# A change to a kernel

A Trainium2 kernel in Tile for eight cores. Each change is traced through the code before it is run; then its result is given, and at the end why.

## The inputs

From the reference program:

~~~python
D_MODEL = 1024
BATCH = 1
SEQ = 128
DEPTH = 1
DEC_BATCH = 1
DEC_SEQ = 512
PAST_LEN = 128
GRID_W = 64
EPS = 1e-6
POOL_WIDTH = 256
POOL_GROUPS = 4
POOL_WINDOWS = (2, 4, 8, 16)
HYENA_WIDTH = 256
HYENA_BANDS = 16
HYENA_EMB = 1 + 2 * HYENA_BANDS
HYENA_FFN = 64
SCONV_WIDTH = 256
NA_HEADS = 8
NA_HEAD_DIM = 64
NA_WIDTH = NA_HEADS * NA_HEAD_DIM
NA_ROWS = 8
NA_COLS = 16
QBLK_COLS = 16
KBLK_COLS = 32
CTX_QBLK = 128
N_BRANCH = 4
IN_WIDTH = POOL_WIDTH + 3 * HYENA_WIDTH + 3 * SCONV_WIDTH + 3 * NA_WIDTH
MOE_GROUPS = 4
MOE_EXPERTS_PER_GROUP = 8
MOE_TOP_K = 2
MOE_D_FF = 256
kernel_name = 'hybrid_dit_step'
~~~

The reference program's inputs, by name, type and shape, before any split over the cores:

~~~text
x_prompt: bfloat16 [1, 128, 1024]
x_sample: bfloat16 [1, 512, 1024]
cache_k: bfloat16 [1, 1, 128, 8, 64]
cache_v: bfloat16 [1, 1, 128, 8, 64]
c: bfloat16 [1, 1024]
c_ctx: bfloat16 [1024]
w_ada: bfloat16 [1, 1024, 6144]
b_ada: bfloat16 [1, 6144]
norm_mix: bfloat16 [1, 1024]
w_in: bfloat16 [1, 1024, 3328]
w_gate: bfloat16 [1, 1024, 4096]
b_gate: bfloat16 [1, 4096]
pool_w: bfloat16 [1, 4, 64, 64]
pool_scale: bfloat16 [1, 256]
hyena_conv: bfloat16 [1, 3, 768]
hyena_f1: bfloat16 [1, 33, 64]
hyena_fb1: bfloat16 [1, 64]
hyena_f2: bfloat16 [1, 64, 64]
hyena_fb2: bfloat16 [1, 64]
hyena_f3: bfloat16 [1, 64, 256]
hyena_freq: bfloat16 [1, 64]
hyena_decay: bfloat16 [1, 256]
hyena_bias: bfloat16 [1, 256]
sconv_w: bfloat16 [1, 3, 256]
na_rpb: bfloat16 [1, 8, 15, 31]
w_br_a: bfloat16 [1, 256, 1024]
w_br_b: bfloat16 [1, 256, 1024]
w_br_c: bfloat16 [1, 256, 1024]
w_br_d: bfloat16 [1, 512, 1024]
w_out: bfloat16 [1, 1024, 1024]
norm_ffn: bfloat16 [1, 1024]
w_route_group: bfloat16 [1, 1024, 4]
b_route_group: bfloat16 [1, 4]
w_route_exp: bfloat16 [1, 4, 1024, 8]
b_route_exp: bfloat16 [1, 4, 8]
w_e_gate: bfloat16 [1, 4, 8, 1024, 256]
w_e_up: bfloat16 [1, 4, 8, 1024, 256]
w_e_down: bfloat16 [1, 4, 8, 256, 1024]
norm_final: bfloat16 [1024]
~~~

## The kernel

This version passes the check below. Parts that the changes do not touch are left out, as marked.

~~~python
import numpy as np
import ml_dtypes
from concourse import mybir, bass
BF = mybir.dt.bfloat16
F32 = mybir.dt.float32
I32 = mybir.dt.int32
AF = mybir.ActivationFunctionType
ALU = mybir.AluOpType
AX = mybir.AxisListType
ALLC = ("core_a", "core_b", "hbm")
GRP = [list(range(8))]
EPS = 1e-6
NTOK = 640
SHIFTS = (0, -8, -8, -16)
def input_shard_spec():
    return {
        "cache_k": (None, None, None, ALLC, None),
        "cache_v": (None, None, None, ALLC, None),
        "na_rpb": (None, ALLC, None, None),
        "pool_w": (None, ("core_a", "core_b"), None, "hbm"),
        "pool_scale": (None, ALLC),
        "hyena_f3": (None, None, ALLC),
        "hyena_decay": (None, ALLC),
        "hyena_bias": (None, ALLC),
        "sconv_w": (None, None, ALLC),
        "w_br_a": (None, None, ALLC),
        "w_br_b": (None, None, ALLC),
        "w_br_c": (None, None, ALLC),
        "w_br_d": (None, None, ALLC),
        "w_e_gate": (None, ("core_a", "core_b"), "hbm", None, None),
        "w_e_up": (None, ("core_a", "core_b"), "hbm", None, None),
        "w_e_down": (None, ("core_a", "core_b"), "hbm", None, None),
    }
def _bf(a):
    return np.ascontiguousarray(a).astype(ml_dtypes.bfloat16)
def _dft(L):
    n = 3 * L // 2
    half = n // 2
    k = np.arange(half) + 0.5
    t = np.arange(L)
    ang = 2 * np.pi * np.outer(t, k) / n
    fwd = np.concatenate([np.cos(ang), np.sin(ang)], axis=1)
    ang2 = 2 * np.pi * np.outer(k, t + L // 2) / n
    inv = np.concatenate([np.cos(ang2), np.sin(ang2)], axis=0) * (2.0 / n)
    return fwd, inv
def _ztab(L):
    t = np.arange(L, dtype=np.float64)
    w = (2.0 * np.pi / L) * t
    bands = np.linspace(1e-4, 15, 16)
    return np.concatenate([(t / (L - 1))[:, None], np.cos(w[:, None] * bands), -np.sin(w[:, None] * bands)], axis=-1)
def _consts():
    c = {}
    ident = np.eye(128)
    tri = np.zeros((128, 80))
    for p in range(80):
        tri[:p, p] = 1.0
    ones = np.ones((128, 128))
    iota = np.tile(np.arange(128)[None, :], (128, 1))
    fold = np.zeros((128, 144))
    fold[np.arange(128), 64 + np.arange(128) % 16] = 1.0
    c["misc"] = _bf(np.concatenate([ident, tri, ones, iota, fold], axis=1))
    fs, gs = _dft(512)
    fp, gpp = _dft(128)
    c["fs"] = _bf(fs.reshape(4, 128, 768).transpose(1, 0, 2).reshape(128, -1))
    c["gs"] = _bf(gs.reshape(6, 128, 512).transpose(1, 0, 2).reshape(128, -1))
    gpt = np.zeros((128, 2, 128))
    gpt[:96] = gpp.reshape(2, 96, 128).transpose(1, 0, 2)
    c["fgp"] = _bf(np.concatenate([fp, gpt.reshape(128, 256)], axis=1))
    c["zt"] = np.ascontiguousarray(np.concatenate([_ztab(128), _ztab(512)], axis=0).T).astype(np.float32)
    dist = np.zeros((128, 5))
    dist[:, 0] = -np.abs(np.arange(128) - 64) / 64.0
    for j in range(4):
        dist[:, 1 + j] = -np.abs(np.arange(128) + 128 * j - 256) / 256.0
    f32c = np.zeros((128, 8))
    f32c[:, 0:5] = dist
    f32c[:, 5] = 640 + np.arange(128)
    f32c[:, 6] = -0.5
    f32c[:, 7] = -640 - np.arange(128)
    c["f32c"] = f32c.astype(np.float32)
    mask = np.zeros((16, 8, 4, 8, 32), np.float32)
    for n in range(4):
        kcs = 16 * n + SHIFTS[n]
        for i in range(16):
            qc = 16 * n + i
            ws = min(max(qc - 8, 0), 48)
            for j in range(32):
                kc = kcs + j
                if not (ws <= kc < ws + 16):
                    mask[i, :, n, :, j] = -1e30
    c["mask"] = _bf(mask.reshape(128, 1024))
    pa = np.zeros((4, 128, 11, 128))
    for g, win in enumerate((2, 4, 8, 16)):
        def amat(L):
            t = np.arange(L)
            lo = np.clip(t - win // 2, 0, L)
            hi = np.clip(t - win // 2 + win, 0, L)
            a = np.zeros((L, L))
            for x in range(L):
                a[lo[x]:hi[x], x] = 1.0 / (hi[x] - lo[x])
                a[x, x] -= 1.0
            return a
        pa[g, :, 0] = amat(128)
        a = amat(512)
        b = 1
        for j in range(4):
            for k in (j - 1, j, j + 1):
                if 0 <= k < 4:
                    pa[g, :, b] = a[k * 128:(k + 1) * 128, j * 128:(j + 1) * 128]
                    b += 1
    c["pool"] = _bf(pa.reshape(4, 128, 11 * 128))
    vals = np.zeros((80, 8, 4, 5))
    for r in range(8):
        vals[:, r, :, 0] = 80 * r
    vals[:, :, :, 1] = np.arange(80)[:, None, None]
    vals[:, :, :, 4] = 1.0
    c["vals"] = _bf(vals.reshape(80, 160))
    return c
def kernel(tc, ins, outs):
    nc = tc.nc
    sp, ac, gp, ve, pe = nc.sync, nc.scalar, nc.gpsimd, nc.vector, nc.tensor
    C = {k: nc.inline_tensor(v, name="cst_" + k).ap() for k, v in _consts().items()}
    def I(name):
        a = ins[name]
        return a.ap() if hasattr(a, "ap") and callable(a.ap) else a[:]
    pid = nc.sync.partition_id()
    with tc.sbuf_pool(name="sb", bufs=1) as sb, tc.sbuf_pool(name="wk", bufs=2) as wk, \
            tc.psum_pool(name="psa", bufs=4) as psa, tc.psum_pool(name="pst", bufs=2) as pst, \
            tc.psum_pool(name="pss", bufs=2) as pss:
        _body(tc, nc, ins, outs, C, pid, sb, wk, psa, pst, pss)
def _body(tc, nc, ins, outs, C, pid, sb, wk, psa, pst, pss):
    sp, ac, gp, ve, pe = nc.sync, nc.scalar, nc.gpsimd, nc.vector, nc.tensor
    ds = bass.ds
    TAGS = {"wo": "b1", "yx": "b1", "yfa": "b1", "junk2": "b12", "xg2": "b11", "xn2": "b7", "xgt2": "b12", "xgt3": "b13", "xt": "b2", "wgu2": "b2", "hT": "b3", "sel": "b3", "x2": "b11", "wcat": "b16", "wed2": "b16", "x1": "hn0", "kva": "zt", "wad2": "b4", "adb": "b4",
            "ht0": "ht", "ht1": "ht", "hct": "ht", "hr0": "hr", "hr1": "hr", "zt1": "hr", "yt": "hn0", "fs": "b5", "yda": "b5", "weu3": "b5",
            "gs": "b6", "wed3": "b6", "wgt": "b7", "weg3": "b7", "mask": "b8", "h2": "b8", "dhi": "b9", "zrow": "b9",
            "wad1": "b10", "G2": "b10", "y3a": "b11", "prod": "b12", "yf": "b12", "gt": "b13", "mo": "b13",
            "s3": "b14", "nlb": "b9", "hn0": "hn0", "poolc": "b15"}
    def T(shape, dt, name):
        return sb.tile(shape, dt, name=name, tag=TAGS.get(name, name))
    def W(shape, dt, tag, bufs=None):
        return wk.tile(shape, dt, name=tag, tag=tag) if bufs is None else wk.tile(shape, dt, name=tag, tag=tag, bufs=bufs)
    def PA():
        return psa.tile([128, 512], F32, name="pa", tag="pa")
    def PT():
        return pst.tile([128, 1024], BF, name="pt", tag="pt")
    def PS():
        return pss.tile([128, 512], F32, name="psm", tag="psm")
    def act(out, in_, func, **kw):
        return ac.activation(out, in_, func, **kw)
    gate_i = [0]
    def after(ap):
        g = nc.dram_tensor(f"gate{gate_i[0]}", [1, 1], ap.dtype)
        gate_i[0] += 1
        sp.dma_start(out=g.ap(), in_=ap)
    crow = T([26, 128], BF, "crow")
    frow = T([3, 64], BF, "frow")
    misc = T([128, 608], BF, "misc")
    ident = misc[:, 0:128]
    tri = misc[0:80, 128:208]
    ones = misc[:, 208:336]
    iota = misc[:, 336:464]
    fold = misc[:, 464:608]
    wad1 = T([128, 8, 256], BF, "wad1")
    wada = ins["w_ada"][0].rearrange("(k p) e -> p k e", p=128)
    xt = T([128, 5, 1024], BF, "xt")
    xs = ins["x_sample"][0].rearrange("(r c) d -> c r d", c=64)
    f32c = T([128, 8], F32, "f32c")
    win = ins["w_in"][0].rearrange("(k p) e -> p k e", p=128)
    wcat = T([128, 8, 448], BF, "wcat")
    w0, w1, w2, w3 = wcat[:, :, 0:128], wcat[:, :, 128:256], wcat[:, :, 256:352], wcat[:, :, 352:448]
    grp = pid // 2
    prow = T([16, 128], BF, "prow")
    zt = T([33, 640], F32, "zt")
    hf1 = T([33, 64], BF, "hf1")
    hf2 = T([64, 64], BF, "hf2")
    hf3 = T([64, 32], BF, "hf3")
    dec = T([128, 32], BF, "dec")
    wad2 = T([128, 8, 512], BF, "wad2")
    bad2 = T([8, 128], BF, "bad2")
    identf = T([128, 128], F32, "identf")
    rpad = T([16, 64], BF, "rpad")
    rpd = nc.dram_tensor("rpd", [18, 64], BF)
    bias = T([128, 4, 256], BF, "bias")
    mask = T([128, 4, 256], BF, "mask")
    rpe = nc.dram_tensor("rpe", [3, 16, 15, 32], BF)
    ckd = T([128, 128], BF, "ckd")
    cv = T([128, 64], BF, "cv")
    fs = T([128, 4, 768], BF, "fs")
    fgp = T([128, 448], BF, "fgp")
    poolc = T([128, 11, 128], BF, "poolc")
    poolw = T([128, 32], BF, "poolw")
    wgt = T([128, 8, 4, 128], BF, "wgt")
    wgs = ins["w_gate"][0].rearrange("(k p) (b c) -> p k b c", p=128, b=4)
    gs = T([128, 6, 512], BF, "gs")
    hp = T([96, 644], BF, "hp")
    zc = T([32, 644], BF, "zc")
    def bcast(out_ap, in_ap, **kw):
        with tc.collective(replica_groups=GRP, shared_outs=[out_ap], sems=1) as cc:
            (r,) = cc.sems
            inc = cc.remote_dma_broadcast_einops(out_ap, in_ap, remote_sem=r, **kw)
            cc.wait_inc(r, inc, acquire=[out_ap])
    def warm(n):
        pw = PA()
        for i in range(n):
            pe.matmul(pw[:], lhsT=ident, rhs=xt[:, 1, 0:512], start=True, stop=True)
    E = mybir.EngineType
    man = tc.manual_schedule(engines={E.SP, E.PE, E.Activation, E.DVE, E.Pool})
    man.__enter__()
    ve.memset(prow[:], 0.0)
    ac.dma_start(out=crow[0:8, :], in_=ins["c"][0].rearrange("(k p) -> k p", p=128))
    ac.dma_start(out=crow[8:16, :], in_=ins["c_ctx"].ap().rearrange("(k p) -> k p", p=128))
    ac.dma_start(out=crow[18:26, :], in_=ins["norm_mix"][0].rearrange("(k p) -> k p", p=128))
    gp.memset(rpad[:], 0.0)
    gp.dma_start(out=rpad[0:15, 16:47], in_=ins["na_rpb"][0, 0])
    gp.dma_start(out=frow[0:1, :], in_=ins["hyena_freq"].ap())
    gp.dma_start(out=frow[1:2, :], in_=ins["hyena_fb1"].ap())
    gp.dma_start(out=frow[2:3, :], in_=ins["hyena_fb2"].ap())
    gp.dma_start(out=hf1[:], in_=ins["hyena_f1"][0])
    gp.dma_start(out=f32c[:], in_=C["f32c"])
    gp.dma_start(out=rpd[1:17, :], in_=rpad[:])
    gp.dma_start(out=hf2[:], in_=ins["hyena_f2"][0])
    gp.dma_start(out=hf3[:], in_=ins["hyena_f3"][0])
    gp.dma_start(out=dec[:], in_=ins["hyena_decay"][0].partition_broadcast(128))
    sp.dma_start(out=misc[:], in_=C["misc"])
    for j in range(4):
        sp.dma_start(out=xt[:, 1 + j, :], in_=xs[16 * j:16 * j + 16])
    sp.dma_start(out=xt[:, 0, :], in_=ins["x_prompt"][0])
    sp.dma_start(out=crow[16:18, :], in_=ins["b_ada"][0][ds(pid * 256, 256)].rearrange("(j p) -> j p", p=128))
    sp.dma_start(out=wad1[:], in_=wada[:, :, ds(pid * 256, 256)])
    sp.dma_start(out=zt[:], in_=C["zt"])
    sp.dma_start(out=w0[:, :, 0:64], in_=win[:, :, ds(pid * 64 + 1792, 64)])
    sp.dma_start(out=w0[:, :, 64:128], in_=win[:, :, ds(pid * 64 + 2304, 64)])
    MAGIC = 12582912.0
    sil = T([16, 128], BF, "sil")
    act(sil[:], crow[0:16, :], AF.Silu)
    ss = T([128, 6], F32, "ss")
    ve.memset(ss[:, 5:6], 0.0)
    junk = T([128, 1024], BF, "junk")
    junk2 = T([128, 1024], BF, "junk2")
    for j in (1, 3, 0):
        act(junk[:], xt[:, j, :], AF.Square, accum_out=ss[:, j:j + 1])
    pt = PT()
    pe.transpose(pt[:, 0:16], sil[:], ident[0:16, 0:16])
    pe.transpose(pt[:, 16:42], crow[:], ident[0:26, 0:26])
    scT = T([128, 16], BF, "scT")
    prA = T([128, 16], F32, "prA")
    ve.scalar_tensor_tensor(out=junk2[:], in0=xt[:, 2, :], scalar=1.0, in1=xt[:, 2, :], op0=ALU.mult, op1=ALU.mult, accum_out=ss[:, 2:3])
    ve.tensor_copy(out=scT[:], in_=pt[:, 0:16])
    ve.tensor_copy(out=prA[:, 0:10], in_=pt[:, 32:42])
    scv = scT[:].rearrange("p (m k) -> p k m", m=2)
    ve.scalar_tensor_tensor(out=junk2[:], in0=xt[:, 4, :], scalar=1.0, in1=xt[:, 4, :], op0=ALU.mult, op1=ALU.mult, accum_out=ss[:, 4:5])
    pt = PT()
    pe.transpose(pt[0:64, 0:3], frow[:], ident[0:3, 0:3])
    prF = T([64, 3], F32, "prF")
    ve.tensor_copy(out=prF[:], in_=pt[0:64, 0:3])
    hf1f = T([33, 64], F32, "hf1f")
    ve.tensor_copy(out=hf1f[:], in_=hf1[:])
    hf2f = T([64, 64], F32, "hf2f")
    ve.tensor_copy(out=hf2f[:], in_=hf2[:])
    fsc = T([64, 1], F32, "fsc")
    ve.tensor_scalar(out=fsc[:], in0=prF[:, 0:1], scalar1=1.0 / (2 * np.pi), scalar2=None, op0=ALU.mult)
    fbs = T([64, 2], F32, "fbs")
    ve.tensor_mul(out=fbs[:], in0=prF[:, 1:3], in1=fsc[:].to_broadcast([64, 2]))
    msx = T([128, 5], F32, "msx")
    ve.tensor_scalar(out=msx[:], in0=ss[:, 0:5], scalar1=1.0 / 1024, scalar2=EPS, op0=ALU.mult, op1=ALU.add)
    rstd = T([128, 5], F32, "rstd")
    gp.tensor_tensor(out=rstd[:], in0=msx[:], in1=f32c[:, 6:7].to_broadcast([128, 5]), op=ALU.pow)
    rhi = T([128, 5], BF, "rhi")
    ve.tensor_copy(out=rhi[:], in_=rstd[:])
    rhf = T([128, 5], F32, "rhf")
    ve.tensor_copy(out=rhf[:], in_=rhi[:])
    rlo = T([128, 5], F32, "rlo")
    ve.tensor_sub(out=rlo[:], in0=rstd[:], in1=rhf[:])
    dhi = T([128, 5, 128], BF, "dhi")
    dlo = T([128, 5, 128], BF, "dlo")
    warm(10)
    pa = PS()
    for j in range(2):
        for k in range(8):
            pe.matmul(pa[:, 2 * j:2 * j + 2], lhsT=wad1[:, k, j * 128:(j + 1) * 128], rhs=scv[:, k, :], start=(k == 0), stop=(k == 7))
    adm = T([128, 2, 2], F32, "adm")
    for j in range(2):
        ve.tensor_scalar(out=adm[:, j, :], in0=pa[:, 2 * j:2 * j + 2], scalar1=prA[:, j:j + 1], scalar2=None, op0=ALU.add)
    for j in (1, 2, 3, 4, 0):
        ve.tensor_scalar(out=dhi[:, j, :], in0=ident, scalar1=rhf[:, j:j + 1], scalar2=None, op0=ALU.mult)
        ve.tensor_scalar(out=dlo[:, j, :], in0=ident, scalar1=rlo[:, j:j + 1], scalar2=None, op0=ALU.mult)
    adall = T([128, 8, 4], F32, "adall")
    bcast(adall[:], adm[:].rearrange("p j m -> p (j m)"), repeat="R p f -> S p R f")
    adv = adall[:].rearrange("p r (j m) -> p (r j) m", m=2)
    geff = T([128, 8, 2], F32, "geff")
    ve.scalar_tensor_tensor(out=geff[:], in0=adv[:, 8:16, :], scalar=1.0,
                            in1=prA[:, 2:10].unsqueeze(2).to_broadcast([128, 8, 2]), op0=ALU.add, op1=ALU.mult)
    def filt_mm(w, h):
        pS = PA()
        pP = PS()
        pe.matmul(pS[0:64, :], lhsT=w[:], rhs=h[:, 128:640], start=True, stop=True)
        pe.matmul(pP[0:64, 0:128], lhsT=w[:], rhs=h[:, 0:128], start=True, stop=True)
        return pS, pP
    pS1, pP1 = filt_mm(hf1f, zt)
    tt = T([64, 640], F32, "ht0")
    rr = T([64, 640], F32, "hr0")
    hn0 = T([64, 640], F32, "hn0")
    act(tt[:, 128:640], pS1[0:64, :], AF.Identity, scale=fsc[:], bias=fbs[:, 0:1])
    act(tt[:, 0:128], pP1[0:64, 0:128], AF.Identity, scale=fsc[:], bias=fbs[:, 0:1])
    after(adm[0:1, 0, 0:1])
    sp.dma_start(out=w1[:, :, 0:64], in_=win[:, :, ds(pid * 64 + 2816, 64)])
    sp.dma_start(out=w1[:, :, 64:128], in_=win[:, :, ds(grp * 64, 64)])
    for b in range(3):
        sp.dma_start(out=w2[:, :, b * 32:(b + 1) * 32], in_=win[:, :, ds(pid * 32 + 256 + 256 * b, 32)])
    sp.dma_start(out=mask[:].rearrange("p a b -> p (a b)"), in_=C["mask"])
    sp.dma_start(out=prow[0:4, :], in_=ins["b_gate"][0].rearrange("(b c) -> b c", b=4)[:, ds(pid * 128, 128)])
    sp.dma_start(out=prow[4:7, 0:96].rearrange("t (b c) -> t b c", b=3),
                 in_=ins["hyena_conv"][0].rearrange("t (b c) -> t b c", b=3)[:, :, ds(pid * 32, 32)])
    sp.dma_start(out=prow[7:10, 0:32], in_=ins["sconv_w"][0])
    sp.dma_start(out=prow[10:11, 0:32], in_=ins["pool_scale"].ap())
    sp.dma_start(out=prow[11:12, 0:32], in_=ins["hyena_bias"].ap())
    sp.dma_start(out=ckd[:, 0:64], in_=ins["cache_k"][0, 0, :, 0, :])
    sp.dma_start(out=ckd[:, 64:128], in_=ins["cache_k"][0, 0, :, 0, :])
    sp.dma_start(out=cv[:], in_=ins["cache_v"][0, 0, :, 0, :])
    for b in range(3):
        sp.dma_start(out=w3[:, :, b * 32:(b + 1) * 32], in_=win[:, :, ds(pid * 32 + 1024 + 256 * b, 32)])
    for i, sh in enumerate((0, -8, -16)):
        gp.dma_start(out=rpe[i].rearrange("i d j -> d i j"), in_=bass.AP(rpd, 64 + 31 + sh, [[64, 15], [-1, 16], [1, 32]]))
    for n in range(4):
        i = -SHIFTS[n] // 8
        sp.dma_start(out=bias[:, n, :], in_=bass.AP(rpe, i * 7680 + 7 * 32, [[480, 16], [-32, 8], [1, 256]]))
    sp.dma_start(out=fs[:].rearrange("p a b -> p (a b)"), in_=C["fs"])
    sp.dma_start(out=fgp[:], in_=C["fgp"])
    sp.dma_start(out=wgt[:, :, 0, :], in_=wgs[:, :, 0, ds(pid * 128, 128)])
    sp.dma_start(out=gs[:].rearrange("p a b -> p (a b)"), in_=C["gs"])
    sp.dma_start(out=wgt[:, :, 1, :], in_=wgs[:, :, 1, ds(pid * 128, 128)])
    sp.dma_start(out=poolw[0:64, :], in_=ins["pool_w"][0, 0])
    sp.dma_start(out=poolc[:].rearrange("p a b -> p (a b)"), in_=C["pool"][ds(grp, 1)].rearrange("o p f -> (o p) f"))
    for b in range(2, 4):
        sp.dma_start(out=wgt[:, :, b, :], in_=wgs[:, :, b, ds(pid * 128, 128)])
    wbr = []
    for nm, q in (("w_br_a", 2), ("w_br_b", 2), ("w_br_c", 2), ("w_br_d", 4)):
        t = T([128, q, 128], BF, nm + "_t")
        sp.dma_start(out=t[:], in_=ins[nm][0].rearrange("(p q) c -> p q c", q=q))
        wbr.append(t)
    for m_ in range(2):
        sp.dma_start(out=bad2[4 * m_:4 * m_ + 4, :], in_=ins["b_ada"][0][ds(pid * 512 + 2048, 512)].rearrange("(j p) -> j p", p=128))
    gp.tensor_copy(out=identf[:], in_=ident)
    sp.dma_start(out=wad2[:], in_=wada[:, :, ds(pid * 512 + 2048, 512)])
    xo = T([80, 1024], BF, "xo")
    sp.dma_start(out=xo[0:16, :], in_=ins["x_prompt"][0][ds(pid * 16, 16)])
    sp.dma_start(out=xo[16:80, :], in_=ins["x_sample"][0][ds(pid * 64, 64)])
    gp.tensor_scalar(out=rr[:], in0=tt[:], scalar1=MAGIC, scalar2=MAGIC, op0=ALU.add, op1=ALU.subtract)
    gp.tensor_sub(out=tt[:], in0=tt[:], in1=rr[:])
# ... lines 350 to 352 left out
    for k in range(8):
        pa = PA()
# ... lines 355 to 358 left out
        if k % 2 == 0:
            ve.tensor_scalar(out=hT[:, k, 128:640], in0=pa[:], scalar1=geff[:, k, 0:1], scalar2=adv[:, k, 0:1], op0=ALU.mult, op1=ALU.add)
        else:
            act(hT[:, k, 128:640], pa[:], AF.Identity, scale=geff[:, k, 0:1], bias=adv[:, k, 0:1])
    act(hn0[:], tt[:], AF.Sin, scale=6.2831852)
    for kk in range(2):
        pa = PA()
# ... lines 366 to 370 left out
        for k4 in range(4):
            k = kk * 4 + k4
            if kk == 0:
                ve.tensor_scalar(out=hT[:, k, 0:128], in0=pa[:, k4 * 128:(k4 + 1) * 128], scalar1=geff[:, k, 1:2], scalar2=adv[:, k, 1:2], op0=ALU.mult, op1=ALU.add)
            else:
                act(hT[:, k, 0:128], pa[:, k4 * 128:(k4 + 1) * 128], AF.Identity, scale=geff[:, k, 1:2], bias=adv[:, k, 1:2])
    edec = T([128, 5, 32], F32, "edec")
    zrow = T([128, 1024], BF, "zrow")
    yD = nc.dram_tensor("yD", [768, 1024], BF)
    gp.memset(zrow[:], 0.0)
    for j in range(3):
        sp.dma_start(out=yD[j * 128:(j + 1) * 128, :], in_=zrow[:])
    wr = T([128, 4, 8, 8], BF, "wr")
    wrg = T([128, 8, 4], BF, "wrg")
    sp.dma_start(out=wrg[:], in_=ins["w_route_group"][0].rearrange("(p k) g -> p k g", k=8))
    for g in range(4):
        sp.dma_start(out=wr[:, g], in_=ins["w_route_exp"][0, g].rearrange("(p k) e -> p k e", k=8))
    br = T([1, 36], BF, "br")
    sp.dma_start(out=br[:, 0:4], in_=ins["b_route_group"].ap())
    sp.dma_start(out=br[:, 4:36], in_=ins["b_route_exp"][0].flatten().unsqueeze(0))
    vals = T([80, 8, 4, 5], BF, "vals")
    sp.dma_start(out=vals[:].rearrange("p a b c -> p (a b c)"), in_=C["vals"])
    nfb = T([80, 1024], BF, "nfb")
    sp.dma_start(out=nfb[:], in_=ins["norm_ffn"][0].partition_broadcast(80))
# ... lines 395 to 397 left out
        sp.dma_start(out=wo[:, 2 * i:2 * i + 2], in_=wos[:, 2 * i:2 * i + 2])
    weg, weu, wed = [], [], []
    def load_expert(e, part=3):
        if e == 2:
            ab = T([128, 2, 8, 256], BF, "wgu2")
            a, bb = ab[:, 0], ab[:, 1]
        else:
            a = T([128, 8, 256], BF, f"weg{e}")[:]
            bb = T([128, 8, 256], BF, f"weu{e}")[:]
        d = T([128, 2, 1024], BF, f"wed{e}")
        sp.dma_start(out=a, in_=ins["w_e_gate"][0, 0, e].rearrange("(k p) f -> p k f", p=128))
# ... lines 409 to 411 left out
        def rest():
            sp.dma_start(out=bb, in_=ins["w_e_up"][0, 0, e].rearrange("(k p) f -> p k f", p=128))
            sp.dma_start(out=d[:], in_=ins["w_e_down"][0, 0, e].rearrange("(k p) f -> p k f", p=128))
        if part == 3:
            rest()
        return rest
    def proj(wt, m, part="SP", bufs=None):
        pS, pP = bufs or (PA(), PS())
        for k in range(8 if "S" in part else 0):
            pe.matmul(pS[0:m, :], lhsT=wt[:, k, 0:m], rhs=hT[:, k, 128:640], start=(k == 0), stop=(k == 7))
        for k in range(8 if "P" in part else 0):
            pe.matmul(pP[0:m, 0:128], lhsT=wt[:, k, 0:m], rhs=hT[:, k, 0:128], start=(k == 0), stop=(k == 7))
        return pS, pP
    q2 = T([128, 640], BF, "q2")
    k2 = T([128, 640], BF, "k2")
    def qk_out(sl, p):
        ve.tensor_scalar(out=q2[0:64, sl], in0=p[0:64], scalar1=0.125, scalar2=None, op0=ALU.mult)
        ve.scalar_tensor_tensor(out=q2[64:128, sl], in0=p[0:64], scalar=0.125, in1=q2[0:64, sl], op0=ALU.mult, op1=ALU.subtract)
        act(k2[64:128, sl], p[64:128], AF.Copy)
        act(k2[0:64, sl], p[64:128], AF.Copy)
# ... lines 432 to 462 left out
    def S(n):
        pa = PA()
        if n < 0:
            pe.matmul(pa[:, 0:128], lhsT=q2[:, 0:128], rhs=k2[:, 0:128], start=True, stop=True)
        else:
            kcs = 16 * n + SHIFTS[n]
            ql = q2[:, 128 + 128 * n:256 + 128 * n]
            pe.matmul(pa[:, 0:128], lhsT=ql, rhs=ck2[:], start=True, stop=True)
            pe.matmul(pa[:, 128:384], lhsT=ql, rhs=k2[:, 128 + kcs * 8:384 + kcs * 8], start=True, stop=False)
            pe.matmul(pa[:, 128:384], lhsT=ident, rhs=bias[:, n, :].rearrange("p (r j) -> p j r", r=8), start=False, stop=True)
        w = 128 if n < 0 else 384
        nmx = W([128, 1], F32, "nmx", bufs=5)
        ve.tensor_reduce(out=nmx[:], in_=pa[:, 0:w], axis=AX.X, op=ALU.max, negate=True)
        P = W([128, 384], BF, "P", bufs=3)
# ... lines 477 to 479 left out
    def SM(n):
        w, P, sm = st[n]
        rc = W([128, 1], F32, "rc", bufs=5)
        ve.reciprocal(out=rc[:], in_=sm[:])
        ve.tensor_scalar(out=P[:, 0:w], in0=P[:, 0:w], scalar1=rc[:], scalar2=None, op0=ALU.mult)
    def TR(n):
        w, P, sm = st[n]
        ptt = PT()
        for c in range(w // 128):
            pe.transpose(ptt[:, c * 128:(c + 1) * 128], P[:, c * 128:(c + 1) * 128], ident)
        PTt = W([128, 384], BF, "PTt", bufs=3)
        act(PTt[:, 0:w], ptt[:, 0:w], AF.Copy)
        st[n] = PTt
    def PV(n):
        PTt = st[n]
        po = PS()
        if n < 0:
            pe.matmul(po[0:64, 0:128], lhsT=Vt[:, 8, :], rhs=PTt[:, 0:128], start=True, stop=True)
            act(yd[:, 0:128], po[0:64, 0:128], AF.Copy)
            return
        pe.matmul(po[0:64, 0:128], lhsT=cv[:], rhs=PTt[:, 0:128], start=True, stop=False)
        for h in range(2):
            pe.matmul(po[0:64, 0:128], lhsT=Vt[:, 2 * n + h, :], rhs=PTt[:, 128 + h * 128:256 + h * 128], start=False, stop=(h == 1))
        act(yd[:, 128 + 128 * n:256 + 128 * n], po[0:64, 0:128], AF.Copy)
    def tperm(ap):
        return ap.rearrange("p (c r) -> p r c", r=8)
    def tnat(ap):
        return ap.rearrange("p (r c) -> p r c", r=8)
    pS, pP = proj(w2, 96)
    ve.tensor_add(out=bias[:], in0=bias[:], in1=mask[:])
    S(-1)
    S(0)
# ... lines 512 to 545 left out
    def gate_mm(b):
        return (b,) + proj(wgt[:, :, b, :], 128)
    def gate_act(g):
        b, pS, pP = g
        act(gt[:, b, 128:640], pS[:], AF.Tanh, scale=0.5, bias=bg2[:, b:b + 1])
        act(gt[:, b, 0:128], pP[:, 0:128], AF.Tanh, scale=0.5, bias=bg2[:, b:b + 1])
# ... lines 552 to 569 left out
    for j in range(5):
        off = 0 if j == 0 else 130 + (j - 1) * 128
        pe.transpose(pt[:, j * 32:(j + 1) * 32], u[:, off:off + 128], ident[0:32, 0:32])
    ve.tensor_copy(out=un[:], in_=pt[:, 0:160].rearrange("p (a b) -> p a b", a=5))
# ... lines 574 to 594 left out
    pa = PS()
# ... lines 596 to 609 left out
    pa = PA()
# ... lines 611 to 613 left out
    for j in range(4):
        kk = [k for k in (j - 1, j, j + 1) if 0 <= k < 4]
        for i, k in enumerate(kk):
            pe.matmul(pa[0:64, j * 128:(j + 1) * 128], lhsT=pn[:, 1 + k, :], rhs=poolc[:, b, :], start=(i == 0), stop=(i == len(kk) - 1))
            b += 1
# ... lines 619 to 621 left out
    pa = PS()
# ... lines 623 to 645 left out
    pa = PS()
# ... lines 647 to 667 left out
    for (o, uo, p) in ((128, 130, pi1[0:32, :]), (0, 0, pi2[0:32, 0:128])):
        n = 512 if o else 128
        ve.scalar_tensor_tensor(out=yt[:, o:o + n], in0=u[:, uo:uo + n], scalar=prT[0:32, 11:12], in1=p, op0=ALU.mult, op1=ALU.add)
        if o:
            ve.tensor_mul(out=tperm(y3[:, 1, 128:640]), in0=tnat(yt[:, 128:640]), in1=tnat(hc[0:32, 130:642]))
        else:
            ve.tensor_mul(out=y3[:, 1, 0:128], in0=yt[:, 0:128], in1=hc[0:32, 0:128])
    g = gate_mm(2)
# ... lines 676 to 682 left out
    adD = nc.dram_tensor("adD", [2, 8, 512], BF)
    y3a = T([128, 2, 3, 640], BF, "y3a")
    yda = T([128, 4, 640], BF, "yda")
    kva = T([128, 8, 128], BF, "kva")
    with tc.collective(replica_groups=GRP, shared_outs=[y3a[:], yda[:], adD.ap()], sems=3) as cc:
        r1, r2, r3 = cc.sems
        i2 = cc.remote_dma_broadcast_einops(yda[:], yd[:], remote_sem=r2, repeat="R (p q) f -> S (R p) q f", sizes=dict(q=4))
        i1 = cc.remote_dma_broadcast_einops(y3a[:], y3[:], remote_sem=r1, repeat="R (p q) b f -> S (R p) q b f", sizes=dict(q=2))
        i3 = cc.remote_dma_broadcast_einops(adD.ap().rearrange("m r (j f) -> m r j f", j=4), adr[:], remote_sem=r3, repeat="R (m j) f -> S m R j f", sizes=dict(m=2))
        cc.wait_inc(r2, i2, acquire=[yda[:]])
        cc.wait_inc(r1, i1, acquire=[y3a[:]])
        cc.wait_inc(r3, i3, acquire=[adD.ap()])
    adb = T([80, 4, 1024], BF, "adb")
    sp.dma_start(out=adb[0:16].rearrange("p a b -> p (a b)"), in_=adD[1].flatten().partition_broadcast(16))
    sp.dma_start(out=adb[16:80].rearrange("p a b -> p (a b)"), in_=adD[0].flatten().partition_broadcast(64))
    for j in range(3, 6):
        sp.dma_start(out=yD[j * 128:(j + 1) * 128, :], in_=zrow[:])
    mT = T([128, 8, 80], BF, "mT")
    prod = T([128, 4, 640], BF, "prod")
    def br_mm(b, o, n):
        pa = PA()
        nq = 4 if b == 3 else 2
        for q in range(nq):
            rhs = yda[:, q, o:o + n] if b == 3 else y3a[:, q, b, o:o + n]
            pe.matmul(pa[:, 0:n], lhsT=wbr[b][:, q, :], rhs=rhs, start=(q == 0), stop=(q == nq - 1))
        ve.scalar_tensor_tensor(out=prod[:, b, o:o + n], in0=gt[:, b, o:o + n], scalar=1.0, in1=pa[:, 0:n], op0=ALU.add, op1=ALU.mult)
# ... lines 709 to 718 left out
    pa = PA()
# ... lines 720 to 729 left out
    mall = T([128, 8, 80], BF, "mall")
    bcast(mall[:], mT[:], rearrange="R p S t -> S p R t")
    warm2 = PA()
    for i in range(14):
# ... lines 734 to 738 left out
    QS = (slice(0, 512), slice(512, 768), slice(768, 1024))
    for i, sl in enumerate(QS):
        pa = PA()
        w = sl.stop - sl.start
# ... lines 743 to 747 left out
    def rms(name, s2):
        a = T([80, 1], F32, name + "a")
        ve.tensor_reduce(out=a[:], in_=s2, axis=AX.X, op=ALU.add)
        cq = T([80, 1], F32, name + "c")
        gp.tensor_tensor(out=cq[:], in0=a[:], in1=f32c[0:80, 6:7], op=ALU.pow)
        return cq
    rs2 = rms("r2", ss2[:])
    h2 = T([80, 1024], BF, "h2")
# ... lines 756 to 765 left out
    hD = nc.dram_tensor("hD", [640, 1024], BF)
    cmb = T([80, 32], F32, "cmb")
    cma = T([80, 8, 4], F32, "cma")
    with tc.collective(replica_groups=GRP, shared_outs=[hD.ap(), cma[:], kva[:]], sems=3) as cc:
        r1, r2, r4 = cc.sems
        i1 = cc.remote_dma_broadcast_einops(hD.ap(), h2[:], remote_sem=r1, repeat="R p f -> S (R p) f")
        pl = PS()
        for k in range(8):
# ... lines 774 to 776 left out
        lg = T([80, 36], F32, "lg")
        ve.tensor_copy(out=lg[:], in_=pl[0:80, 0:36])
        ngm = T([80, 1], F32, "ngm")
        ve.tensor_reduce(out=ngm[:], in_=lg[:, 0:4], axis=AX.X, op=ALU.max, negate=True)
        ge = T([80, 4], F32, "ge")
        gsum = T([80, 1], F32, "gsum")
        act(ge[:], lg[:, 0:4], AF.Exp, bias=ngm[:], accum_out=gsum[:])
        gm = T([80, 4], F32, "gm")
        ve.tensor_scalar(out=gm[:], in0=lg[:, 0:4], scalar1=ngm[:], scalar2=0.0, op0=ALU.add, op1=ALU.is_lt)
        elm = T([80, 32], F32, "elm")
        ve.scalar_tensor_tensor(out=elm[:].rearrange("p (g e) -> p g e", g=4), in0=gm[:].unsqueeze(2).to_broadcast([80, 4, 8]), scalar=-1e30,
                                in1=lg[:, 4:36].rearrange("p (g e) -> p g e", g=4), op0=ALU.mult, op1=ALU.add)
        m8 = T([80, 8], F32, "m8")
        ve.max(out=m8[:], in_=elm[:])
        nm1 = T([80, 1], F32, "nm1")
        ve.tensor_scalar(out=nm1[:], in0=m8[:, 0:1], scalar1=-1.0, scalar2=None, op0=ALU.mult)
        ee = T([80, 32], F32, "ee")
        e2 = T([80, 1], F32, "e2")
        act(e2[:], m8[:, 1:2], AF.Exp, bias=nm1[:])
        act(ee[:], elm[:], AF.Exp, bias=nm1[:])
        den = T([80, 1], F32, "den")
        ve.scalar_tensor_tensor(out=den[:], in0=e2[:], scalar=1.0, in1=gsum[:], op0=ALU.add, op1=ALU.mult)
        rden = T([80, 1], F32, "rden")
        ve.reciprocal(out=rden[:], in_=den[:])
        ve.scalar_tensor_tensor(out=cmb[:], in0=elm[:], scalar=m8[:, 1:2], in1=ee[:], op0=ALU.is_ge, op1=ALU.mult)
        ve.tensor_scalar(out=cmb[:], in0=cmb[:], scalar1=rden[:], scalar2=None, op0=ALU.mult)
        i2 = cc.remote_dma_broadcast_einops(cma[:], cmb[:].rearrange("p (s e) -> p s e", s=8), remote_sem=r2, rearrange="R p S e -> S p R e")
        i4 = cc.remote_dma_broadcast_einops(kva[:], kv[:], remote_sem=r4, repeat="R p f -> S p R f")
        cc.wait_inc(r1, i1, acquire=[hD.ap()])
        cc.wait_inc(r2, i2, acquire=[cma[:]])
        cc.wait_inc(r4, i4, acquire=[kva[:]])
    ac.preload_act_table(AF.Silu)
    after(cma[0:1, 0, 0:1])
    ld2()
    mk = T([80, 36], BF, "mk")
    ve.memset(mk[:, 32:36], 0.0)
    cmf = cma[:].rearrange("p r e -> p (r e)")
    ve.tensor_scalar(out=mk[:, 0:32], in0=cmf, scalar1=0.0, scalar2=None, op0=ALU.is_gt)
    pq = PS()
    pe.matmul(pq[0:80, 0:36], lhsT=tri, rhs=mk[:], start=True, stop=False)
    for r in range(8):
        pe.matmul(pq[0:80, 4 * (r + 1):36].rearrange("p (r e) -> p r e", e=4), lhsT=ones[0:80, 0:80],
                  rhs=mk[:, 4 * r:4 * r + 4].unsqueeze(1).to_broadcast([80, 8 - r, 4]), start=False, stop=(r == 7))
    mk0 = T([80, 32], F32, "mk0")
    ve.tensor_scalar(out=mk0[:], in0=cmf, scalar1=0.0, scalar2=1000.0, op0=ALU.is_le, op1=ALU.mult)
    ve.tensor_copy(out=vals[:, :, :, 2], in_=cma[:])
    ve.tensor_sub(out=vals[:, :, :, 3], in0=cma[:], in1=vals[:, :, :, 2])
    cntf = T([1, 4], F32, "cntf")
    ve.tensor_copy(out=cntf[:], in_=pq[0:1, 32:36])
    pos = T([80, 32], F32, "pos")
    ve.tensor_add(out=pos[:], in0=pq[0:80, 0:32], in1=mk0[:])
    def warm_pe(n):
        pw = PA()
        for i in range(n):
            pe.matmul(pw[:], lhsT=ident, rhs=wbr[3][:].rearrange("p a b -> p (a b)"), start=True, stop=True)
    sela = T([80, 4, 8, 128], BF, "sel")
    def select(e):
        for r in range(8):
            ve.tensor_scalar(out=sela[:, e, r, :], in0=iota[0:80, :], scalar1=pos[:, 4 * r + e:4 * r + e + 1], scalar2=None, op0=ALU.is_equal)
    def index_mm(e):
        pi = PS()
        for r in range(8):
            pe.matmul(pi[:, 0:5], lhsT=sela[:, e, r, :], rhs=vals[:, r, e, :], start=(r == 0), stop=(r == 7))
        return pi
    def fetch(e, pi, it=None, xg=None):
        iva = (it or it1)[0]
        ve.tensor_copy(out=iva[:, e, :], in_=pi[:, 0:5])
        ig = W([128, 1], I32, "ig", bufs=4)
        ve.tensor_add(out=ig[:], in0=iva[:, e, 0:1], in1=iva[:, e, 1:2])
        if xg is None:
            xg = (W([128, 1024], BF, "xg", bufs=2) if e < 2 else T([128, 1024], BF, f"xgt{e}"))[:]
        gp.indirect_dma_start(out=xg, out_offset=None, in_=hD.ap(), in_offset=bass.IndirectOffsetOnAxis(ap=ig[:, :1], axis=0))
        return xg
    def islots(n):
        return (T([128, 4, 5], F32, "iva" + n), T([128, 4], F32, "idf" + n), T([128, 4], I32, "isc" + n), T([128, 4], F32, "wsl" + n))
    it1 = islots("1")
    it2 = islots("2")
    yx = T([128, 5, 1024], BF, "yx")
    def slots(it=None):
        iva, idf, isc, wsl = it or it1
        ve.scalar_tensor_tensor(out=idf[:], in0=iva[:, :, 0], scalar=f32c[:, 5:6], in1=iva[:, :, 1], op0=ALU.add, op1=ALU.add)
        ve.scalar_tensor_tensor(out=isc[:], in0=iva[:, :, 4], scalar=f32c[:, 7:8], in1=idf[:], op0=ALU.mult, op1=ALU.add)
        ve.tensor_add(out=wsl[:], in0=iva[:, :, 2], in1=iva[:, :, 3])
    def gather_T(xg, xgT=None):
        if xgT is None:
            xgT = W([128, 8, 128], BF, "xgT")[:]
        pts = []
        for h in range(2):
            pt = PT()
            for k in range(4):
                pe.transpose(pt[:, k * 128:(k + 1) * 128], xg[:, (4 * h + k) * 128:(4 * h + k + 1) * 128], ident)
            pts.append(pt)
        ve.tensor_copy(out=xgT[:, 0:4], in_=pts[0][:, 0:512].rearrange("p (k c) -> p k c", k=4))
        act(xgT[:, 4:8], pts[1][:, 0:512].rearrange("p (k c) -> p k c", k=4), AF.Copy)
        return xgT
    def gate_up(e, xgT, mid=None, hid=None):
        pg = PA()
        for f in range(4):
            if f == 2 and mid is not None:
                mid()
            wt = weg[e] if f < 2 else weu[e]
            for k in range(8):
                pe.matmul(pg[:, f * 128:(f + 1) * 128], lhsT=wt[:, k, (f % 2) * 128:(f % 2) * 128 + 128], rhs=xgT[:, k, :], start=(k == 0), stop=(k == 7))
        sg = W([128, 256], BF, "sg")
        act(sg[:], pg[:, 0:256], AF.Silu)
        if hid is None:
            hid = W([128, 2, 128], BF, "hid")[:]
        ve.tensor_mul(out=hid.rearrange("p a b -> p (a b)"), in0=sg[:], in1=pg[:, 256:512])
        return hid
    def down(e, hid, it=None):
        iva, idf, isc, wsl = it or it1
        ye = W([128, 1024], BF, "ye")
        for hf in range(2):
            pd = PA()
            for f in range(2):
                pe.matmul(pd[:], lhsT=hid[:, f, :], rhs=wed[e][:, f, hf * 512:hf * 512 + 512], start=(f == 0), stop=(f == 1))
            if hf == 0:
                ve.tensor_scalar(out=ye[:, 0:512], in0=pd[:], scalar1=wsl[:, e:e + 1], scalar2=None, op0=ALU.mult)
            else:
                act(ye[:, 512:1024], pd[:], AF.Copy, scale=wsl[:, e:e + 1])
        gp.indirect_dma_start(out=yD.ap(), out_offset=bass.IndirectOffsetOnAxis(ap=isc[:, e:e + 1], axis=0), in_=ye[:], in_offset=None, compute_op=ALU.add)
    cmx = T([1, 1], I32, "cmx")
    ve.tensor_reduce(out=cmx[:], in_=cntf[0:1, :], axis=AX.X, op=ALU.max)
    d = [None] * 4
    xT = [None] * 4
    hd = [None] * 4
    select(0)
    warm_pe(2)
    p0 = index_mm(0)
    select(1)
    d[0] = fetch(0, p0)
    after(d[0][0:1, 0:1])
    load_expert(3)
    nlb = T([80, 1024], BF, "nlb")
    sp.dma_start(out=nlb[:], in_=ins["norm_final"].ap().partition_broadcast(80))
    sp.dma_start(out=outs[2][0, 0], in_=kva[:, :, 0:64])
    sp.dma_start(out=outs[3][0, 0], in_=kva[:, :, 64:128])
    warm_pe(2)
    p1 = index_mm(1)
    select(2)
    d[1] = fetch(1, p1)
    warm_pe(3)
    p2 = index_mm(2)
    select(3)
    d[2] = fetch(2, p2)
    warm_pe(3)
    p3 = index_mm(3)
    d[3] = fetch(3, p3)
    slots()
    warm_pe(3)
    xT[0] = gather_T(d[0])
    def nxt(e):
        if e > 0:
            down(e - 1, hd[e - 1])
        if e < 3:
            xT[e + 1] = gather_T(d[e + 1])
    with tc.collective(replica_groups=GRP, shared_outs=[yx[:]], sems=3) as cc:
        for e in range(4):
            hd[e] = gate_up(e, xT[e], lambda: nxt(e))
        down(3, hd[3])
        ve.tensor_scalar(out=nlb[:], in0=nlb[:], scalar1=32.0, scalar2=None, op0=ALU.mult)
        warm_pe(8)
        engs = (E.PE, E.Activation, E.DVE, E.Pool, E.SP)
        cnt = nc.values_load(cmx[0:1, 0:1], engines=engs, min_val=0, max_val=640)
        with tc.If(cnt > 128):
            with tc.For_i(0, 4):
                ve.tensor_scalar(out=pos[:], in0=pos[:], scalar1=-128.0, scalar2=None, op0=ALU.add)
                for e in range(4):
                    select(e)
                    xe = fetch(e, index_mm(e), it2)
                    slots(it2)
                    down(e, gate_up(e, gather_T(xe)), it2)
        warm_pe(18)
        rs = cc.sems
        for i, sl in enumerate(QS):
            inc = cc.remote_dma_broadcast_einops(yx[:, :, sl], yD[0:640, sl], remote_sem=rs[i], rearrange="R (S c j) f -> S (R j) c f", sizes=dict(c=5, j=16))
        for i, sl in enumerate(QS):
            cc.wait_inc(rs[i], inc, acquire=[yx[:, :, sl]])
    ss3 = T([80, 4], F32, "ss3")
    ve.memset(ss3[:, 3:4], 1024.0 * EPS)
    x2 = T([80, 1024], F32, "x2")
    yf = T([80, 1024], BF, "yf")
    xn2 = T([80, 1024], F32, "xn2")
    for i, sl in enumerate(QS):
        pa = PA()
        w = sl.stop - sl.start
        for c in range(5):
            pe.matmul(pa[0:80, 0:w], lhsT=fold[:, 64 - 16 * c:144 - 16 * c], rhs=yx[:, c, sl], start=(c == 0), stop=(c == 4))
        ve.tensor_mul(out=x2[:, sl], in0=pa[0:80, 0:w], in1=adb[:, 3, sl])
        ve.tensor_add(out=x2[:, sl], in0=x2[:, sl], in1=x1[:, sl])
        act(junk[0:80, sl], x2[:, sl], AF.Square, accum_out=ss3[:, i:i + 1])
        if i == 0:
            gp.tensor_mul(out=xn2[:, sl], in0=x2[:, sl], in1=nlb[:, sl])
        if i == 1:
            ve.tensor_mul(out=xn2[:, sl], in0=x2[:, sl], in1=nlb[:, sl])
    rs3 = rms("r3", ss3[:])
    ve.tensor_mul(out=xn2[:, QS[2]], in0=x2[:, QS[2]], in1=nlb[:, QS[2]])
    act(yf[:, 0:384], xn2[:, 0:384], AF.Copy, scale=rs3[:])
    ve.tensor_scalar(out=yf[:, 384:1024], in0=xn2[:, 384:1024], scalar1=rs3[:], scalar2=None, op0=ALU.mult)
    yfa = T([80, 8, 1024], BF, "yfa")
    bcast(yfa[:], yf[:], repeat="R p f -> S p R f")
    sp.dma_start(out=outs[0][0].rearrange("(r p) d -> p r d", r=8), in_=yfa[0:16])
    sp.dma_start(out=outs[1][0].rearrange("(r p) d -> p r d", r=8), in_=yfa[16:80])
    man.__exit__(None, None, None)
~~~

## The check

Each version is built for the chip and then run in the instruction-level simulator with its race detector on. The run must end, and the outputs must be finite and agree with the reference within bounds. A version can fail by a data race, a semaphore race, a deadlock, NaN or inf, wrong values, a read of memory that it has not written, or a refusal by the build. The simulator fills memory that was never written with NaN and refuses most reads of bytes that still belong to an earlier tile. Tile gives a tile its slot at its first write; tiles of one tag take their slots in the order in which the code first writes them, while other ready work may be reordered; a deadlock over slots is found when the kernel is built.

## Change 1, to the kernel above

~~~diff
--- before.py
+++ after.py
@@ -1,6 +1,7 @@
 import numpy as np
 import ml_dtypes
 from concourse import mybir, bass
+from concourse.libnrt import PhysicalAddress, get_dma_mask_from_physical, logical_to_physical_core_id
 BF = mybir.dt.bfloat16
 F32 = mybir.dt.float32
 I32 = mybir.dt.int32
@@ -127,6 +128,16 @@
             tc.psum_pool(name="psa", bufs=4) as psa, tc.psum_pool(name="pst", bufs=2) as pst, \
             tc.psum_pool(name="pss", bufs=2) as pss:
         _body(tc, nc, ins, outs, C, pid, sb, wk, psa, pst, pss)
+def _chip_plan(node):
+    phys = [logical_to_physical_core_id(k, node) for k in range(128)]
+    out = {}
+    for k, ph in enumerate(phys):
+        first = k - k % 8
+        root = phys[first]
+        masks = [get_dma_mask_from_physical(p, root) for p in phys[first + 1:first + 8]]
+        mask = get_dma_mask_from_physical(ph, root) if k % 8 else 0
+        out[ph] = (k % 8, root, mask, sum(m.bit_count() for m in masks))
+    return out
 def _body(tc, nc, ins, outs, C, pid, sb, wk, psa, pst, pss):
     sp, ac, gp, ve, pe = nc.sync, nc.scalar, nc.gpsimd, nc.vector, nc.tensor
     ds = bass.ds
@@ -974,7 +985,21 @@
     act(yf[:, 0:384], xn2[:, 0:384], AF.Copy, scale=rs3[:])
     ve.tensor_scalar(out=yf[:, 384:1024], in0=xn2[:, 384:1024], scalar1=rs3[:], scalar2=None, op0=ALU.mult)
     yfa = T([80, 8, 1024], BF, "yfa")
-    bcast(yfa[:], yf[:], repeat="R p f -> S p R f")
-    sp.dma_start(out=outs[0][0].rearrange("(r p) d -> p r d", r=8), in_=yfa[0:16])
-    sp.dma_start(out=outs[1][0].rearrange("(r p) d -> p r d", r=8), in_=yfa[16:80])
+    plans = [_chip_plan(0), _chip_plan(1)]
+    with tc.collective(replica_groups=GRP, shared_outs=[yfa[:]], sems=1) as cc:
+        (r,) = cc.sems
+        cc.wait_entry_barrier(synchronizes=[yfa[:]])
+        for arm in tc.SwitchCoreId([E.Pool], n=128 if plans[0] == plans[1] else 512):
+            rank, root, mask, total = plans[arm.node_id_4 & 1][arm.pa.phys]
+            if rank == 0:
+                cc.wait_inc(r, total, acquire=[yfa[:]])
+            else:
+                pa_ = PhysicalAddress.from_phys(root)
+                cc.remote_dma(yfa[:, rank, :], yf[:], remote_sem=r, pid=pa_.pnc, routing_id=pa_.rid, dma_engine_mask=mask)
+    oc = outs[0][0].rearrange("(r p) d -> p r d", r=8)
+    ol = outs[1][0].rearrange("(r p) d -> p r d", r=8)
+    sp.dma_start(out=oc[:, 0], in_=yf[0:16])
+    sp.dma_start(out=ol[:, 0], in_=yf[16:80])
+    sp.dma_start(out=oc[:, 1:8], in_=yfa[0:16, 1:8])
+    sp.dma_start(out=ol[:, 1:8], in_=yfa[16:80, 1:8])
     man.__exit__(None, None, None)
~~~

### Trace

1. The diff, in order.
 - Hunk 1 imports three names from `concourse.libnrt`.
 - Hunk 2 adds `_chip_plan(node)`. It maps each physical core to rank `k % 8`, the root's physical id, a DMA engine mask and a total of mask bits.
 - Hunk 3 replaces the last `bcast` into `yfa` (tag b1, [80,8,1024] BF) with a collective holding one semaphore `r`, an entry barrier and a `SwitchCoreId` on Pool. It also splits the two output DMAs into four: slice 0 from `yf`, slices 1 to 7 from `yfa`.

2. Hunk 2 by hand. For k=0: first=0, root=`phys[0]`, and `masks` covers phys[1] to phys[7]. The entry is (0, root, 0, sum of bits). For k=3 the entry is (3, phys[0], mask of core 3 towards the root, the same sum). For k=127, first=120 and rank 7. The root's own mask is 0 and its arm never uses it. The seven masks in the sum are the ones that ranks 1 to 7 use, computed by the same call.

3. Does `wait_inc(r, total, ...)` match the increments? Seven senders each issue one `remote_dma` with `dma_engine_mask=mask`. The Trainium skill's page on DMA says each participating engine's last descriptor is a strongly ordered +1 to the semaphore, landing after that engine's data. With one +1 per engine in the mask, the seven add up to the sum of `bit_count()`. Rank 0 waits for all of it, so no partial set of increments can meet the wait. Whether the remote form pads each DMA to 16 is not stated by the Trainium skill. The explicit mask and sum are consistent with an unpadded count, so nothing contradicts the wait.

4. Can a remote write arrive before the root is ready? `yfa` shares tag b1 with `wo` and `yx`. The root's last reads of `yx` are the fold matmuls, `rhs=yx[:, c, sl]`. `cc.wait_entry_barrier(synchronizes=[yfa[:]])` stands before the switch, so a sender starts only after every core has entered with its `yfa` ready. That line closes the early write.

5. Is `yf` ready when Pool sends it? `act(yf[:, 0:384], ...)` on Activation and the `ve.tensor_scalar` on 384:1024 write all 1024 columns on 80 partitions. The send names `yf[:]`, so the dependence is visible to the scheduler. Shapes: `yfa[:, rank, :]` is [80,1024] and `yf[:]` is [80,1024]. They agree.

6. The root's outputs, traced on rank 0. `oc` is [16 partitions, 8, 1024] and `ol` is [64, 8, 1024]. `oc[:, 0]` takes `yf[0:16]`, the root's own prompt tokens, which matches `x_prompt` loaded at `pid * 16`. `oc[:, 1:8]` takes `yfa[0:16, 1:8]`, seven slices written by ranks 1 to 7. `ol` does the same with partitions 16 to 79. `acquire=[yfa[:]]` orders the SP reads after the Pool wait. On the root all eight slices are filled, and slice 0 of `yfa` is never read.

7. The same lines on rank 3. Its arm is the `else`: it sends `yf` to the root's `yfa[:, 3, :]`. The destination core is the root, through `pid=pa_.pnc, routing_id=pa_.rid`. It waits on nothing, and nobody sends to rank 3, since every sender's target is `root`. The four SP DMAs stand outside the switch, so rank 3 issues them too.

8. Who wrote rank 3's `yfa[0:16, 1:8]` before `sp.dma_start(out=oc[:, 1:8], in_=yfa[0:16, 1:8])`? In the removed code, `bcast(yfa[:], yf[:], repeat="R p f -> S p R f")` filled all eight slices on every core, and every core waited through `cc.wait_inc(r, inc, acquire=[out_ap])`. The removed block took that write and that wait away on seven cores. No memset of `yfa` and no other local write is printed. The slice at rank index 3 is named in the program text as a destination, but its bytes land on the root. On rank 3 the whole tile is unwritten.

9. What lies in those bytes? The b1 slot holds the largest tile of the tag. `yx` is 5 x 1024 x 2 = 10240 bytes per partition and `yfa` is 8 x 1024 x 2 = 16384. Slices 1 to 7 cover bytes 2048 to 16383. Bytes 2048 to 10239 were last written as `yx`. Bytes 10240 to 16383 were last written as whatever larger earlier b1 tile reached them, `wo` being a candidate (its allocation line is left out). So the reads on ranks 1 to 7 touch another tile's bytes, and the checker refuses that. If the new tile's arrival marks the bytes as unwritten, they are read as never-written memory instead.

10. Could the barrier or `shared_outs=[yfa[:]]` count as a write on a non-root core? Both name the tile for ordering and slot ownership. Neither moves data into it. Only a receive does, and on rank 3 none is addressed there. Could the output read from non-root cores be ignored by the check? The values on rank 3 would be wrong in any case: `oc[:, 0]` there gets rank 3's own tokens, in place of rank 0's. The design thus leans on only the root's outputs being used. That would excuse values, but the SP read of unwritten SBUF still executes on seven cores.

11. Remaining places. With `n=128` or 512 arms, `plans[arm.node_id_4 & 1][arm.pa.phys]` is keyed by physical id; the keys come from 128 logical cores of one node, so lookups depend on the same numbering. The switch involves Pool only, while the root's wait reaches SP through the acquire. No cycle appears: senders wait on the barrier alone, and the root waits on senders. SBUF use does not grow.

12. Weighing. The root's path is sound in count, shape and order. The certain fault is on ranks 1 to 7: `in_=yfa[0:16, 1:8]` and `in_=yfa[16:80, 1:8]` are issued with no receive into that core's tile, so they read bytes left by `yx` or an earlier b1 tile. This is met on every schedule. The remaining doubt is whether the check marks such a tile as unwritten per core, and whether non-root outputs count. The forecast is a refused read of unwritten or stale memory.

Verdict before the run: it reads memory that it has not written, or goes out of bounds (chance of passing: 33 in 100).

### Result

The version read memory that it had not written, or went out of bounds.

~~~text
concourse.bass_interp.WorkerFailure: Worker process crashed during simulation: 3 (exit code 1), 4 (exit code 1), 5 (exit code 1), 6 (exit code 1), 7 (exit code 1), 8 (exit code 1)
Worker 3 raised RuntimeError: Attempt to read data for sbuf tensor yfa_2075 (id: 244) accessed memory that's potentially conflicting with
- wo_449 (line 150, id: 72)
- yx_1234 (line 150, id: 184)
~~~

## Why change 1 failed

Another version passed the same check. Against the failing version:

~~~diff
--- before.py
+++ after.py
@@ -998,8 +998,9 @@
                 cc.remote_dma(yfa[:, rank, :], yf[:], remote_sem=r, pid=pa_.pnc, routing_id=pa_.rid, dma_engine_mask=mask)
     oc = outs[0][0].rearrange("(r p) d -> p r d", r=8)
     ol = outs[1][0].rearrange("(r p) d -> p r d", r=8)
-    sp.dma_start(out=oc[:, 0], in_=yf[0:16])
-    sp.dma_start(out=ol[:, 0], in_=yf[16:80])
-    sp.dma_start(out=oc[:, 1:8], in_=yfa[0:16, 1:8])
-    sp.dma_start(out=ol[:, 1:8], in_=yfa[16:80, 1:8])
+    with tc.If(pid == 0):
+        sp.dma_start(out=oc[:, 0], in_=yf[0:16])
+        sp.dma_start(out=ol[:, 0], in_=yf[16:80])
+        sp.dma_start(out=oc[:, 1:8], in_=yfa[0:16, 1:8])
+        sp.dma_start(out=ol[:, 1:8], in_=yfa[16:80, 1:8])
     man.__exit__(None, None, None)
~~~

The four output DMAs stand after the switch, so every core issues them. Only rank 0's `yfa` receives data: each other arm runs `cc.remote_dma(yfa[:, rank, :], yf[:], ...)` addressed to `root`. The removed `bcast(yfa[:], yf[:], repeat="R p f -> S p R f")` had filled all eight slices on every core; that is what protected the read before.

On a non-root core nothing writes `yfa`, yet `sp.dma_start(out=oc[:, 1:8], in_=yfa[0:16, 1:8])` and its `ol` twin read it. `yfa` shares tag `b1` with `wo` and `yx`, so those bytes still belong to them. Worker 3 reports that conflict, naming `yfa_2075`, `wo_449` and `yx_1234`; six workers, 3 to 8, are listed as crashed, and how worker numbers map to cores is not printed. Which of the two DMAs raised it is not named.

The deciding rule is the checker's, from the message and the stated check: most reads of bytes that still belong to an earlier tile are refused, and the SP reads of `yfa` are among them. A wait adds no data: by default `wait_inc` declares a count that later accesses of the acquired buffer wait for.

`with tc.If(pid == 0):` puts all four DMAs on core 0 alone, which removes the reads rather than hiding them. On a chip the seven cores would copy stale bytes into their own `outs`; whether anything uses those outputs is not printed, so harm there is unsettled and not run.

The trace in hindsight. The forecast was right. Step 8 decided it: no write fills the non-root cores' `yfa`. Step 9 gave the `b1` owners, and the message confirms both, `wo` included, which had rested on a left-out line.
Step 9's sizes are right: 10240 bytes per partition for `yx` and 16384 for `yfa`; the message does not give the byte ranges.
Step 6 is false in "after the Pool wait", and step 11 repeats it in "the root's wait reaches SP through the acquire": by default `wait_inc` executes nothing on Pool, and the later SP reads of `yfa` themselves wait for the count. Step 7's "It waits on nothing" is also too strong: rank 3 passes the entry barrier, and the join pads its arm up to the largest announced count. Neither slip changes the verdict, since no wait fills the tile.
Step 11's "keyed by physical id; the keys come from 128 logical cores of one node" is read off `_chip_plan`; that `arm.pa.phys` uses the same numbering is not printed, and the passing version keeps that plan.
Step 3 left the padding of the count open; the passing version keeps `total`, and under the simulator it is met. The result settles step 10's doubt: to the checker of reads, neither the barrier nor `shared_outs` counts as a write.

To carry over. When an all-core broadcast is replaced by sends to one root, check every later read of the destination tile on the cores that no longer receive, and whether that read is limited to the root.
